# A change to a kernel

A Trainium2 kernel in raw Bass. Each change is traced through the code before it is run; then its result is given, and at the end why.

## The inputs

From the reference program:

~~~python
D_MODEL = 1024
BATCH = 1
SEQ = 256
DEPTH = 2
HEAD_DIM = 64
ROPE_THETA = 10000.0
NORM_EPS = 1e-6
QUERY_BLOCK = 128
A_Q_HEADS = 8
A_KV_HEADS = 2
A_WINDOW = 128
B_HEADS = 8
C_HEADS = 8
C_PATTERNS = ((128, 1), (512, 4), (2048, 16))
D_HEADS = 8
MOBA_BLOCK = 256
MOBA_TOPK = 3
MOBA_Q_CHUNK = 16
PEER_HEADS = 8
PEER_N_KEYS = 128
PEER_N_EXPERTS = PEER_N_KEYS * PEER_N_KEYS
PEER_TOPK = 16
PEER_D_KEY = 256
PEER_TOKEN_CHUNK = 128
N_EVEN = (DEPTH + 1) // 2
N_ODD = DEPTH // 2
AB_IN = (A_Q_HEADS + 2 * A_KV_HEADS + 3 * B_HEADS) * HEAD_DIM
AB_OUT = (A_Q_HEADS + B_HEADS) * HEAD_DIM
CD_IN = 3 * (C_HEADS + D_HEADS) * HEAD_DIM
CD_OUT = (C_HEADS + D_HEADS) * HEAD_DIM
kernel_name = 'hybrid_swa_stick_dilated_moba_peer'
_drawn_inputs = setup_inputs
def setup_inputs(seed: int = 0) -> dict:
    key = jax.random.key(seed)
    ks = jax.random.split(key, 21)
    D = D_MODEL
    def nrm(k, shape, scale):
        return jax.random.normal(k, shape, jnp.float32) * scale
    return {
        'x': nrm(ks[0], (BATCH, SEQ, D), 1.0),
        'c': nrm(ks[1], (BATCH, D), 1.0),
        'ada_w': nrm(ks[2], (DEPTH, D, 6 * D), 0.5 * D ** -0.5),
        'ada_b': nrm(ks[3], (DEPTH, 6 * D), 0.02),
        'norm_mix_g': 1.0 + nrm(ks[4], (DEPTH, D), 0.02),
        'norm_ffn_g': 1.0 + nrm(ks[5], (DEPTH, D), 0.02),
        'w_in_ab': nrm(ks[6], (N_EVEN, D, AB_IN), D ** -0.5),
        'w_out_ab': nrm(ks[7], (N_EVEN, AB_OUT, D), AB_OUT ** -0.5),
        'sinks_a': nrm(ks[8], (N_EVEN, A_Q_HEADS), 1.0),
        'qnorm_a': 1.0 + nrm(ks[9], (N_EVEN, HEAD_DIM), 0.02),
        'knorm_a': 1.0 + nrm(ks[10], (N_EVEN, HEAD_DIM), 0.02),
        'w_in_cd': nrm(ks[11], (N_ODD, D, CD_IN), D ** -0.5),
        'w_out_cd': nrm(ks[12], (N_ODD, CD_OUT, D), CD_OUT ** -0.5),
        'qnorm_c': 1.0 + nrm(ks[13], (N_ODD, HEAD_DIM), 0.02),
        'knorm_c': 1.0 + nrm(ks[14], (N_ODD, HEAD_DIM), 0.02),
        'qnorm_d': 1.0 + nrm(ks[15], (N_ODD, HEAD_DIM), 0.02),
        'knorm_d': 1.0 + nrm(ks[16], (N_ODD, HEAD_DIM), 0.02),
        'peer_wq': nrm(ks[17], (DEPTH, D, PEER_HEADS * PEER_D_KEY), D ** -0.5),
        'peer_subkeys': nrm(ks[18], (DEPTH, 2, PEER_N_KEYS, PEER_D_KEY // 2), (PEER_D_KEY // 2) ** -0.5),
        'peer_u': nrm(ks[19], (DEPTH, PEER_N_EXPERTS, D), D ** -0.5),
        'peer_v': nrm(ks[20], (DEPTH, PEER_N_EXPERTS, D), 1.0),
    }
def setup_inputs(seed=0):
    import zlib
    import numpy as np
    out = dict(_drawn_inputs(seed))
    spreads = {}
    factors = {'norm_mix_g': 2.89,
     'sinks_a': 4.446,
     'qnorm_a': 6.495,
     'knorm_a': 5.92,
     'qnorm_c': 8.0,
     'knorm_c': 8.0,
     'qnorm_d': 8.0,
     'knorm_d': 8.0}
    for name, (base, spread) in spreads.items():
        noise = np.random.default_rng([zlib.crc32(name.encode()), seed]).standard_normal(out[name].shape)
        drawn = base * np.exp(spread * noise) if base else spread * noise
        out[name] = jnp.asarray(drawn.astype(out[name].dtype))
    for name, factor in factors.items():
        out[name] = (out[name] * factor).astype(out[name].dtype)
    return out
~~~

## The kernel

This version passes the check below. Parts that the changes do not touch are left out, as marked.

~~~python
import numpy as np
from contextlib import ExitStack
import concourse.bass as bass
from concourse import mybir
F32 = mybir.dt.float32
F32R = mybir.dt.float32r
U32 = mybir.dt.uint32
ALU = mybir.AluOpType
ACT = mybir.ActivationFunctionType
AX = mybir.AxisListType.X
P = 128
T = 256
TILES = T // P
D = 1024
KC = D // P
HD = 64
NH = 8
LAYERS = 2
EPS = 1e-6
BIG = 1e30
SCALE = HD ** -0.5
TRI = 3 * P
NKEYS = 128
PHEADS = 8
TOPK = 16
NE = NKEYS * NKEYS
ROUTES = PHEADS * TOPK
U_STEP = 8
V_STEP = 4
V_PLAIN = 32
RING = 4
CONST = {}
# ... lines 33 to 38 left out
CONST_N = _at
def constants():
    c = np.zeros((P, CONST_N), np.float32)
    def put(name, a):
        c[:, CONST[name][0]:CONST[name][1]] = a
# ... lines 44 to 67 left out
def spread(a, axis, n):
    a = a.unsqueeze(axis)
    shape = list(a.shape)
    shape[axis] = n
    return a.to_broadcast(shape)
def trunk_kernel(nc, x, c, ada_w, ada_b, norm_mix_g, norm_ffn_g, w_in_ab, w_out_ab, sinks_a, qnorm_a,
# ... lines 74 to 76 left out
    with ctx:
        base = (nc.sbuf_base + 31) // 32 * 32
        KB = 1024
        def at(name, kb, shape, dt=F32):
            return nc.alloc_sbuf_tensor_at(name, [P] + shape, dt, offset=base + int(kb * KB))
        W = at("W", 0, [NKEYS, T])
# ... lines 83 to 108 left out
        ada = [at(f"ada{n}", kb, [KC, 512]) for n, kb in enumerate((172, 96, 112))]
        acc_a = at("acc_a", 192, [4, 512])
        acc_b = at("acc_b", 80, [8, 512])
        acc_1 = at("acc_1", 8, [12, 512])
        ada_1 = [at(f"ada_1_{n}", kb, [2048]) for n, kb in enumerate((0, 160))]
        h = at("h", 180, [TILES, D])
        g_mix = at("g_mix", 188, [D])
        g_ffn = at("g_ffn", 136, [D])
        tok = [at(f"tok{n}", 180 + 4 * n if n < 5 else 140, [TILES, 512]) for n in range(6)]
        hi = [at(f"hi{n}", kb, [D], F32R) for n, kb in enumerate((128, 192, 136, 140))]
        lo = [at(f"lo{n}", kb, [D], F32R) for n, kb in enumerate((132, 196))]
        S = at("S", 112, [TILES * PHEADS, 2, NKEYS])
        uT = [at(f"uT{n}", kb, [D]) for n, kb in enumerate((152, 188, 144, 148))]
        ring = [at("ring0", 156, [D])] + [at(f"ring{n}", 172 + 4 * n, [D]) for n in range(1, RING)]
        hT_hi = at("hT_hi", 160, [KC, T], F32R)
        hT_lo = at("hT_lo", 168, [KC, T], F32R)
        w_hi = [at(f"w_hi{n}", 144 + n, [T], F32R) for n in range(4)]
        w_lo = [at(f"w_lo{n}", 148 + n, [T], F32R) for n in range(4)]
        zeros = at("zeros", 152, [512], F32R)
        one_1 = at("one_1", 140, [4, 4, NKEYS])
        one_2 = at("one_2", 176, [4, 4, NKEYS])
        routes_T = at("routes_T", 136, [3, T])
        cols = {e: at(f"cols_{e}", 139 + 0.25 * n, [2, 16]) for n, e in enumerate(("dve", "act", "pool"))}
        gap = at("gap", 148, [4, 2, NKEYS])
        x_back = at("x_back", 64, [TILES, D])
        gate_b = at("gate_b", 72, [D])
        yg = at("yg", 180, [TILES, D])
        ident = at("ident", 200, [P])
        iota = at("iota", 200.5, [P])
        routes = at("routes", 201, [3, T])
        subk = at("subk", 201, [2, P])
        subk_T = at("subk_T", 202, [2, P])
        cond = at("cond", 203, [4, KC])
        silu = at("silu", 207.6875, [KC])
        gains = at("gains", 204, [4, HD])
        stat = at("stat", 207.625, [8])
        ssq = at("ssq", 205.125, [2, 64])
        sink = at("sink", 205.75, [8])
        smax = [at(f"smax{n}", 206 + n / 8, [3, 4, 2]) for n in range(2)]
        fix = at("fix", 204, [2, NKEYS])
        cut = at("cut", 205, [TOPK * TOPK])
# ... lines 150 to 154 left out
        ps = ctx.enter_context(nc.psum_tensor("ps", [P, 8, 512], F32))
        x_keep = nc.dram_tensor("x_keep", [TILES, P, D], F32, kind="Internal").ap()
        gate_keep = nc.dram_tensor("gate_keep", [1, D], F32, kind="Internal").ap()
        def sem(name):
            return ctx.enter_context(nc.semaphore(name))
        def k_(name):
            a, b = CONST[name]
            return cst[:, a:b]
        cst_in, x_in, out_sem = sem("tables_in"), sem("x_in"), sem("out_done")
        layer_done = sem("layer_done")
        COUNTS = dict(
            c_in=16, bias_a=16, bias_b=16, ada_1_b0=16, ada_1_b1=16, ada_1_b2=16, cst_in=16, ada_in0=32, ada_in1=80, ada_in2=80, ada_1_in0=192, ada_1_in1=192, w_in0=16, w_in1=16, w_in2=16,
            w_in3=16, w_in4=16, w_in5=0, w_out=16, g_mix=16, gains=48, g_ffn=16, subk=16, wq=64, x_kept=32,
            x_back=32, **{f"u_in{n}": NKEYS // RING * 64 for n in range(RING)},
            **{f"v_in{n}": NKEYS // RING * 16 for n in range(RING)},
            ada_sum=12, w_in_mult=20, mix_T=4, qk_turned=4, scores=4, p_turned=4, y=4, w_out_mult=2, subk_turned=1,
            ffn_T=4, qry=8, S_mult=8, u_mult=NKEYS + 4, routes_turned=1, gate_mult=T // 4 + 4,
            v_mult=NKEYS + 4, v_all=1,
            acc_zero=1, mix_lo=4, ada_1_used=3 * KC + 2, ada_used=12, mix_norm=2, ssq=1, roped=2, masked=4, p_ready=2, softplus=2, log_w=2, max=2, mixed=2, ffn_norm=2,
            x_read=1, ffn_lo=4, wq_lo=6, u_turned=NKEYS + RING, route_step=0, gate_in=1, routed=1, gated=T // 4 + 4,
            hot_dve=T // 4 + 4, cols_dve=T // 16, dve_held=0, zeros=1, v_lo=NKEYS + RING,
            c_exp=1, ada_done=12, w_in_hi=20, mix_rms=2, mix_hi=4, proj_out=10, qk_rms=1, qk_T=4, ln_done=2, pT=4, exp=2, y_out=4,
            subk_T=1, ffn_rms=2, ffn_hi=4, wq_hi=8, qry_out=8, S_out=8, u_gelu=NKEYS // 2 + 4, u_hi=NKEYS, act_held=0,
            hot_act=T // 4 + 4, cols_act=T // 16, gap=T // 16, gate_exp=1, routes_T=1, v_hi=NKEYS,
            acc_1_zero=3, acc_b_zero=1, w_in_lo=20, wq_lo_pool=2,
            u_lo=NKEYS + 4, hot_pool=T // 4 + 4, cols_pool=T // 16, pool_held=0)
        SEMS = {n: sem(n) for n in COUNTS}
        def w_in(l, n):
            return (w_in_cd_sb if l else w_in_ab_sb)[n][:, :, :]
        def acc(l, n):
            return acc_1[:, n, :] if l else acc_a[:, n, :] if n < 4 else acc_b[:, n - 4, :]
        def ada_bank(l, n):
            return 4 + n % 4 if l == 0 and n >= 4 else n % 4
        def ada_buf(n):
            buf = [n % 3 if n < 4 else 1 + n % 2 for n in range(12)]
            before = [m for m in range(n) if buf[m] == buf[n]]
            return buf[n], len(before), before[-1] if before else None
        def s(name):
            return SEMS[name]
        def after(name, l, count):
            return SEMS[name], count + COUNTS[name] * l if l else count
        chain = {n: sem(f"{n}_step") for n in ("dve", "act", "pool")}
        steps = {n: 0 for n in chain}
        def link(eng, name, ins):
            steps[name] += 1
            ins.then_inc(chain[name], 1)
            eng.wait_ge(chain[name], steps[name])
# ... lines 202 to 204 left out
        SETS = [[(0, 512), (512, 256), (1792, 512), (768, 512), (1280, 512)],
                [(0, 512), (512, 512), (1536, 512), (2048, 512), (1024, 512), (2560, 512)]]
        TOKEN_SETS = [3, 6]
        GROUPS = [2 * TOKEN_SETS[0] + 4, 2 * TOKEN_SETS[1]]
        PIECES = [[(n, u) for n in range(len(SETS[l])) for u in range(4)] for l in range(LAYERS)]
        ROOTS = [{13: 0}, {13: 0, 22: 1}]
        def piece(w, l, n, u):
            return w[:, 2 * u:2 * u + 2, :] if n < TOKEN_SETS[l] else w[:, :, P * u:P * u + P]
        def piece_hi(l, n, i):
            a = 2 if n < TOKEN_SETS[l] else KC
            m = SETS[l][n][1] if n < TOKEN_SETS[l] else P
            return w_in_hi[l][i % 2][:, 0:a * m].rearrange("p (a m) -> p a m", a=a)
        NORMS = [[(0, 0, 8, 0), (1, 0, 2, 1)],
                 [(0, 0, 8, 0), (1, 0, 8, 1), (2, 0, 8, 2), (3, 0, 8, 3)]]
        def perm(a):
            return a.rearrange("t (q c j) -> t c q j", q=4, c=KC)
        uv = peer_u.rearrange("l (g i j) (q d) -> l q j i g d", g=4, i=32, q=4)
        vv = peer_v.rearrange("l (i j) d -> l j i d", j=NKEYS)
        QT = [[(qk_T[0], qk_T[1]), (qk_T[2], qk_T[3])]] * 2
        def p_bank(q):
            return 0 if q == 3 else 4
        def v_at(l, q, i):
            if l == 0:
                return (1, P + HD * q) if q < 2 else (2, HD * (4 * (q - 2) + i))
            return (4 if q < 2 else 5, HD * (4 * (q % 2) + i))
        def pick(R, half, dst):
            eq = cand[:, :, :]
            R(nc.vector.tensor_tensor(eq, spread(topf[:, 2, :], 2, TOPK), spread(iota[:, 0:TOPK], 1, TOPK),
                                      ALU.is_equal))
            R(nc.vector.tensor_tensor(eq, eq, spread(topf[:, half, :], 1, TOPK), ALU.mult))
            R(nc.vector.tensor_reduce(dst, eq, AX, ALU.add))
        @block.sync
        def _(sp):
            sp.dma_start(cond[:, 0, :], c.rearrange("a (p c) -> p (a c)", c=KC)).then_inc(s("c_in"), 16)
            def load_ada(n):
                buf, _, last = ada_buf(n)
                if last is not None:
                    sp.wait_ge(*after("ada_used", 0, last + 1))
                sp.dma_start(ada[buf][:, :, :],
                             ada_w[0].rearrange("(p c) n -> p c n", c=KC)[:, :, 512 * n:512 * n + 512]
                             ).then_inc(s(f"ada_in{buf}"), 16)
# ... lines 246 to 257 left out
            for l in range(LAYERS):
                def load_w_in(n, l=l):
                    a, m = SETS[l][n]
                    sp.dma_start(w_in(l, n), w_in_l[l].rearrange("(p c) n -> p c n", c=KC)[:, :, a:a + m]
                                 ).then_inc(s(f"w_in{n}"), 16)
# ... lines 263 to 288 left out
                             ).then_inc(s("subk"), 16)
                sp.wait_ge(*after("y", l, 4))
                for q in range(4):
                    sp.dma_start(wq[32 * q:32 * q + 32, :, :],
                                 peer_wq[l, 256 * q:256 * q + 256, :].rearrange("(c j) n -> j c n", j=32)
                                 ).then_inc(s("wq"), 16)
                sp.wait_ge(*after("mixed", l, TILES))
                sp.wait_ge(*after("ada_done", l, 12))
                sp.dma_start(x_keep.rearrange("t p d -> p t d"), xs[:, :, :]).then_inc(s("x_kept"), 16)
                sp.dma_start(gate_keep, mod[0:1, 5, :]).then_inc(s("x_kept"), 16)
                sp.wait_ge(*after("x_kept", l, 32))
                sp.wait_ge(*after("ffn_lo", l, 4))
                sp.wait_ge(*after("x_read", l, 1))
                with sp.Fori(0, NKEYS // U_STEP) as it:
                    for b in range(U_STEP):
                        sp.wait_ge(*after("u_turned", l, it * U_STEP + (b + 1)))
                        for q in range(4):
                            sp.dma_start(ring[b % RING][32 * q:32 * q + 32, :].rearrange("i (g d) -> i g d", g=4),
                                         uv[l, q, bass.ds(it * U_STEP + b, 1)].rearrange("a i g d -> (a i) g d")
                                         ).then_inc(s(f"u_in{b % RING}"), 16)
                sp.wait_ge(*after("gated", l, T // 4 + 4))
                def load_v(blk, b):
                    sp.wait_ge(*after("v_lo", l, blk + 1))
                    sp.dma_start(ring[b][:, :], vv[l, bass.ds(blk, 1)].rearrange("a i d -> (a i) d")
                                 ).then_inc(s(f"v_in{b}"), 16)
                with sp.Fori(0, (V_PLAIN if l == 0 else NKEYS) // V_STEP) as it:
                    for b in range(V_STEP):
                        load_v(it * V_STEP + b, b)
                if l == 0:
                    def load_bias(third):
                        sp.wait_ge(*after("acc_1_zero", 0, third + 1))
                        sp.dma_start(acc_1[0:1, 4 * third:4 * third + 4, :],
                                     ada_b[1:2, 2048 * third:2048 * third + 2048].rearrange("a (m d) -> a m d", m=4)
                                     ).then_inc(s(f"ada_1_b{third}"), 16)
                    load_bias(0)
                    load_bias(1)
                    for third in range(3):
                        if third == 1:
                            load_bias(2)
                        with sp.Fori(0, KC // 2) as it:
                            for b in range(2 * V_STEP):
# ... lines 330 to 346 left out
        def _(pe):
            mm, tr = nc.tensor.matmul, nc.tensor.transpose
            pe.wait_ge(cst_in, 32)
            for l in range(LAYERS):
                pe.wait_ge(*after("cst_in", l, 16))
                def ada_sums(n0, n1):
                    for n in range(n0, n1):
                        if l == 0:
                            pe.wait_ge(*after("ada_used", 0, n + 1))
                        if n >= 4:
                            pe.wait_ge(*after("ada_done", l, n - 3))
                        mm(ps[:, ada_bank(l, n), :], k_("neg_ones"), acc(l, n), start=True, stop=True
                           ).then_inc(s("ada_sum"), 1)
# ... lines 360 to 402 left out
                def q_of(q, i):
                    e = 64 * (i % 2)
                    return (QT[l][q // 2][0][e:e + 64, 2 * (q % 2) + i // 2, :],
                            QT[l][q // 2][1][e:e + 64, 2 * (q % 2) + i // 2 if (l, q // 2) != (0, 0) else q % 2, :])
                def scores(q):
                    if q:
                        pe.wait_ge(*after("masked", l, q))
                    for i in range(4):
                        qq, kk = q_of(q, i)
                        if l == 0 and q >= 2:
                            mm(ps[:, i, 0:T], kk[:, 0:P], qq, start=True, stop=True)
                            last = mm(ps[:, i, T:TRI], kk[:, P:T], qq[:, P:T], start=True, stop=True)
                        else:
                            mm(ps[:, i, 0:P], qq[:, 0:P], kk[:, 0:P], start=True, stop=True)
                            last = mm(ps[:, i, P:TRI], qq[:, P:T], kk, start=True, stop=True)
                    last.then_inc(s("scores"), 1)
# ... lines 419 to 438 left out
                def times_v(q):
                    pe.wait_ge(*after("pT", l, q + 1))
                    if q == 3:
                        pe.wait_ge(*after("y_out", l, q))
                    for i in range(4):
                        e = 64 * (i % 2)
                        buf, col = v_at(l, q, i)
                        v = tok[buf]
                        mm(ps[e:e + 64, 4 + i // 2, 0:T], v[:, 0, col:col + HD], pT[:, i, 0:T], start=True, stop=False)
                        last = mm(ps[e:e + 64, 4 + i // 2, P:T], v[:, 1, col:col + HD], pT[:, i, T:TRI],
                                  start=False, stop=True)
                    last.then_inc(s("y"), 1)
# ... lines 451 to 475 left out
                    for half in range(2):
                        if t:
                            pe.wait_ge(*after("ffn_lo", l, half + 1))
                        for j in range(4):
                            last = tr(ps[:, 6 + half, P * j:P * j + P], hf[:, t, P * (4 * half + j):P * (4 * half + j) + P], ident[:, :])
                        last.then_inc(s("ffn_T"), 1)
                pe.wait_ge(*after("ffn_lo", l, 4))
                for g in range(PHEADS):
                    if g >= 4:
                        pe.wait_ge(*after("qry_out", l, g - 3))
                    pe.wait_ge(*after("wq_hi", l, g + 1))
                    pe.wait_ge(*(after("wq_lo_pool", l, g + 1) if g < 2 else after("wq_lo", l, g - 1)))
                    for j in range(2):
                        n = 0
                        for w, m in ((wq_hi, hT_hi), (wq_hi, hT_lo), (wq_lo, hT_hi)):
                            for k in range(KC):
                                last = mm(ps[:, g % 4, T * j:T * j + T], w[g % 2][:, k, P * j:P * j + P], m[:, k, :],
                                          start=n == 0, stop=n == 3 * KC - 1)
                                n += 1
                    last.then_inc(s("qry"), 1)
                pe.wait_ge(*after("qry_out", l, PHEADS))
                pe.wait_ge(*after("subk_T", l, 1))
                for n in range(8):
                    t, g = n // 4, n % 4
                    if n >= 4:
                        pe.wait_ge(*after("S_out", l, n - 3))
                    for j in range(4):
                        last = mm(ps[:, 4 + n % 4, P * j:P * j + P], qryT[:, 4 * g + j, P * t:P * t + P],
                                  subk_T[:, j % 2, :], start=True, stop=True)
                    last.then_inc(s("S_mult"), 1)
                pe.sem_inc(s("u_mult"), 4)
                with pe.Fori(0, NKEYS // U_STEP) as it:
                    for b in range(U_STEP):
                        dst = ps[:, (b // 2) % 4, T * (b % 2):T * (b % 2) + T]
                        if b % 2 == 0:
                            pe.wait_ge(*after("u_gelu", l, it * (U_STEP // 2) + (b // 2 + 1)))
                        pe.wait_ge(*after("u_hi", l, it * U_STEP + (b + 1)))
                        n = 0
                        for w, m in ((hi[b % 4], hT_hi), (hi[b % 4], hT_lo), (lo[b % 2], hT_hi)):
                            if w is lo[b % 2]:
                                pe.wait_ge(*after("u_lo", l, it * U_STEP + (b + 5)))
                            for k in range(KC):
                                last = mm(dst, w[:, P * k:P * k + P], m[:, k, :], start=n == 0, stop=n == 3 * KC - 1)
                                n += 1
                        last.then_inc(s("u_mult"), 1)
                pe.wait_ge(*after("routed", l, 1))
                pe.wait_ge(*after("u_gelu", l, NKEYS // 2 + 4))
                for a in range(3):
                    for t in range(TILES):
                        last = tr(ps[:, 4 + a, P * t:P * t + P], routes[:, a, P * t:P * t + P], ident[:, :])
                last.then_inc(s("routes_turned"), 1)
                pe.sem_inc(s("gate_mult"), 4)
                with pe.Fori(0, T // 16) as it:
                    for b in range(4):
                        pe.wait_ge(*after("gated", l, it * 4 + (b + 1)))
                        pe.wait_ge(*after("hot_dve", l, it * 4 + (b + 5)))
                        pe.wait_ge(*after("hot_pool", l, it * 4 + (b + 5)))
                        pe.wait_ge(*after("hot_act", l, it * 4 + (b + 5)))
                        for k in range(4):
                            last = mm(ps[:, b, P * k:P * k + P], one_1[:, b, k, :], one_2[:, b, k, :],
                                      start=True, stop=True)
                        last.then_inc(s("gate_mult"), 1)
                pe.wait_ge(*after("zeros", l, 1))
                for g in range(4):
                    last = mm(ps[:, 4 + g, :], zeros[:, 0:P], zeros[:, :], start=True, stop=False)
                pe.sem_inc(s("v_mult"), 4)
                with pe.Fori(0, NKEYS // V_STEP) as it:
                    for b in range(V_STEP):
                        pe.wait_ge(*after("v_hi", l, it * V_STEP + (b + 1)))
                        pe.wait_ge(*after("v_lo", l, it * V_STEP + (b + 1 + RING)))
                        for w, v in ((w_hi[b], hi[b]), (w_lo[b], hi[b]), (w_hi[b], lo[b % 2])):
                            for g in range(4):
# ... lines 548 to 555 left out
        def _(dve):
            V = nc.vector
            L = lambda ins: link(dve, "dve", ins)
            for l in range(LAYERS):
                if l:
                    dve.wait_ge(layer_done, l)
                def ada_products(n0, n1):
                    for n in range(n0, n1):
                        buf, use, _ = ada_buf(n)
                        dve.wait_ge(*after(f"ada_in{buf}", 0, 16 * (use + 1)))
                        for k in range(KC):
                            ins = V.scalar_tensor_tensor(acc(0, n), ada[buf][:, k, :], silu[:, k:k + 1], acc(0, n),
                                                         ALU.mult, ALU.add)
                            if k < KC - 1:
                                L(ins)
                        ins.then_inc(s("ada_used"), 1)
# ... lines 572 to 582 left out
                def gain_of(gain, gain_in, scale):
                    dve.wait_ge(*after(gain_in, l, 16))
                    L(V.scalar_tensor_tensor(gain[:, :], mod[:, scale, :], 1.0, gain[:, :], ALU.add, ALU.mult))
                def norm(t, gain, shift, mid, add, done, rms):
                    dve.wait_ge(*after(rms, l, t + 1))
                    L(V.reciprocal(stat[:, 4 + t:5 + t], stat[:, 2 + t:3 + t]))
                    L(V.scalar_tensor_tensor(mid[:, t, :], xs[:, t, :], stat[:, 4 + t:5 + t], gain[:, :],
                                             ALU.mult, ALU.mult))
                    add(t, mod[:, shift, :]).then_inc(done, 1)
                def add_mix(t, shift):
                    return V.tensor_tensor(h[:, t, :], h[:, t, :], shift, ALU.add)
                def add_ffn(t, shift):
                    return V.tensor_tensor(hf[:, t, :].rearrange("p (c q j) -> p q c j", c=KC, q=4),
                                           yg[:, t, :].rearrange("p (q c j) -> p q c j", c=KC, q=4),
                                           shift.rearrange("p (q c j) -> p q c j", c=KC, q=4), ALU.add)
# ... lines 598 to 726 left out
                    dve.wait_ge(*after("w_out_mult", l, t + 1))
                    y = ps[:, 2 * t:2 * t + 2, :]
                    L(V.tensor_tensor(yg[:, t, :], y.rearrange("p a n -> p (a n)"), mod[:, 2, :], ALU.mult))
                    L(V.tensor_tensor(xs[:, t, :], xs[:, t, :], yg[:, t, :], ALU.add))
                    V.tensor_copy(stat[:, 5:6], stat[:, 5:6]).then_inc(s("mixed"), 1)
                    norm(t, g_ffn, 3, yg, add_ffn, s("ffn_norm"), "ffn_rms")
                V.tensor_copy(stat[:, 0:1], stat[:, 0:1]).then_inc(s("x_read"), 1)
                for t in range(TILES):
                    for half_ in range(2):
                        dve.wait_ge(*after("ffn_hi", l, 2 * t + half_ + 1))
                        V.tensor_tensor(hT_lo[:, 4 * half_:4 * half_ + 4, P * t:P * t + P],
                                        ps[:, 6 + half_, :].rearrange("p (c t) -> p c t", c=4),
                                        hT_hi[:, 4 * half_:4 * half_ + 4, P * t:P * t + P],
                                        ALU.subtract).then_inc(s("ffn_lo"), 1)
                dve.sem_inc(s("u_turned"), RING)
                for g in range(2, PHEADS):
                    dve.wait_ge(*after("wq_hi", l, g + 1))
                    dve.wait_ge(*after("qry", l, g - 1))
                    V.tensor_tensor(wq_lo[g % 2][:, :, :], wq[:, :, 2 * P * g:2 * P * g + 2 * P],
                                    wq_hi[g % 2][:, :, :], ALU.subtract).then_inc(s("wq_lo"), 1)
                dve.wait_ge(*after("S_out", l, 8))
                dve.wait_ge(*after("x_kept", l, 32))
                with dve.Fori(0, NKEYS // U_STEP) as it:
                    def turn(b):
                        dve.wait_ge(*after(f"u_in{b % RING}", l, it * (U_STEP // RING * 64) + 64 * (b // RING + 1)))
                        dve.wait_ge(*after("u_lo", l, it * U_STEP + (b + 1)))
                        V.transpose(uT[b % 4][:, :], ring[b % RING][:, :]).then_inc(s("u_turned"), 1)
                    rs = s("route_step")
                    n_ = [0]
                    def R(ins):
                        n_[0] += 1
                        ins.then_inc(rs, 1)
                        dve.wait_ge(rs, n_[0])
                    def top16(src, spare, vals, idx):
                        R(V.max(vals[:, 0:8], src))
                        V.max_index(idx[:, 0:8], vals[:, 0:8], src)
                        R(V.match_replace(spare, vals[:, 0:8], src, -3e38))
                        R(V.max(vals[:, 8:16], spare))
                        R(V.max_index(idx[:, 8:16], vals[:, 8:16], spare))
                    R(V.tensor_copy(fix[:, :, :], S[:, bass.ds(it, 1), :, :].rearrange("p a h n -> p (a h) n")))
                    turn(0)
                    top16(fix[:, 0, :], cut[:, 0:NKEYS], topv[:, 0, :], topi[:, 0, :])
                    turn(1)
                    top16(fix[:, 1, :], cut[:, 0:NKEYS], topv[:, 1, :], topi[:, 1, :])
                    turn(2)
                    R(V.tensor_tensor(cand[:, :, :], spread(topv[:, 0, :], 2, TOPK), spread(topv[:, 1, :], 1, TOPK),
                                      ALU.add))
                    flat = cand[:, :, :].rearrange("p a b -> p (a b)")
                    top16(flat, cut[:, :], topv[:, 2, :], topi[:, 2, :])
                    turn(3)
                    V.tensor_copy(topf[:, 0:2, :], topi[:, 0:2, :])
                    R(V.tensor_scalar(topb[:, :], topi[:, 2, :], 4, None, ALU.logical_shift_right))
                    R(V.tensor_copy(topf[:, 2, :], topb[:, :]))
                    pick(R, 0, routes[:, 0, bass.ds(it * TOPK, TOPK)])
                    turn(4)
                    R(V.tensor_scalar(topb[:, :], topi[:, 2, :], 15, None, ALU.bitwise_and))
                    R(V.tensor_copy(topf[:, 2, :], topb[:, :]))
                    pick(R, 1, routes[:, 1, bass.ds(it * TOPK, TOPK)])
                    turn(5)
                    R(V.tensor_copy(routes[:, 2, bass.ds(it * TOPK, TOPK)], topv[:, 2, :]))
                    turn(6)
                    turn(7)
                    dve.sem_clear(rs)
                gt = routes[:, 2, :].rearrange("p (n k) -> p n k", k=TOPK)
                gs = cut[:, 0:T].rearrange("p (n k) -> p n k", k=TOPK)
                L(V.tensor_tensor(gs, gt, spread(gt[:, :, 0], 2, TOPK), ALU.subtract))
                V.tensor_copy(cand[:, 0, :], gs[:, :, 0]).then_inc(s("gate_in"), 1)
                dve.wait_ge(*after("gate_exp", l, 1))
                L(V.tensor_reduce(topf[:, 0, :], gs, AX, ALU.add))
                L(V.reciprocal(topf[:, 1, :], topf[:, 0, :]))
                V.tensor_tensor(gt, gs, spread(topf[:, 1, :], 2, TOPK), ALU.mult).then_inc(s("routed"), 1)
                dve.wait_ge(*after("routes_T", l, 1))
                dve.sem_inc(s("gated"), 4)
                dve.sem_inc(s("hot_dve"), 4)
                def take(it, d):
                    dve.wait_ge(*after("hot_dve", l, it * 4 + (4 * d + 4)))
                    dve.sem_inc(s("dve_held"), 1)
                    V.tensor_copy(cols["dve"][:, :, :], routes_T[:, 1:3, bass.ds(it * 16 + 16 * d, 16)]
                                  ).then_inc(s("cols_dve"), 1)
                    dve.wait_ge(*after("cols_dve", l, it + (d + 1)))
                def rows(it, d, b):
                    dve.wait_ge(*after("gate_mult", l, it * 4 + (4 * d + b + 1)))
                    if b % 2 == 0:
                        c = cols["dve"][:, :, 4 * b:4 * b + 1]
                        V.tensor_scalar(one_2[:, b, 0, :], iota[:, :], c[:, 0, :], c[:, 1, :],
                                        ALU.is_equal, ALU.mult)
                    V.tensor_tensor(one_1[:, b, :, :], spread(iota[:, :], 1, 4),
                                    spread(routes_T[:, 0, bass.ds(it * 16 + (16 * d + 4 * b), 4)], 2, NKEYS),
                                    ALU.is_equal).then_inc(s("hot_dve"), 1)
                def times(it, b):
                    dve.wait_ge(*after("gate_mult", l, it * 4 + (b + 5)))
                    w = W[:, :, bass.ds(it * 16 + 4 * b, 4)].rearrange("p j t -> p t j")
                    V.tensor_tensor(w, w, ps[:, b, :].rearrange("p (t j) -> p t j", t=4),
                                    ALU.mult).then_inc(s("gated"), 1)
                def gate_turn(it, last):
                    rows(it, 0, 2)
                    times(it, 0)
                    rows(it, 0, 3)
                    times(it, 1)
                    if not last:
                        take(it, 1)
                        rows(it, 1, 0)
                    times(it, 2)
                    if not last:
                        rows(it, 1, 1)
                    times(it, 3)
                take(0, 0)
                rows(0, 0, 0)
                rows(0, 0, 1)
                with dve.Fori(0, T // 16 - 1) as it:
                    gate_turn(it, False)
                gate_turn(T // 16 - 1, True)
                dve.wait_ge(*after("gated", l, T // 4 + 4))
                V.memset(zeros[:, :].bitcast(F32), 0.0).then_inc(s("zeros"), 1)
                dve.sem_inc(s("v_lo"), RING)
                def split_v(blk, b):
                    dve.wait_ge(*after("v_hi", l, blk + 1))
                    V.tensor_tensor(w_lo[b][:, :], W[:, bass.ds(blk, 1), :].rearrange("p a t -> p (a t)"),
                                    w_hi[b][:, :], ALU.subtract)
                    dve.wait_ge(*after("v_mult", l, blk + 3))
                    V.tensor_tensor(lo[b % 2][:, :], ring[b][:, :], hi[b][:, :],
                                    ALU.subtract).then_inc(s("v_lo"), 1)
                with dve.Fori(0, (V_PLAIN if l == 0 else NKEYS) // V_STEP) as it:
                    for b in range(V_STEP):
                        split_v(it * V_STEP + b, b)
                if l == 0:
                    dve.sem_inc(s("ada_1_used"), 2)
                    for third in range(3):
                        dve.wait_ge(*after(f"ada_1_b{third}", 0, 16))
                        a1 = acc_1[:, 4 * third:4 * third + 4, :].rearrange("p m n -> p (m n)")
                        with dve.Fori(0, KC // 2) as it:
                            for b in range(2 * V_STEP):
                                split_v(it * 2 * V_STEP + (V_PLAIN + 2 * V_STEP * (KC // 2) * third + b), b % V_STEP)
                                if b % V_STEP == 1:
                                    r = b // V_STEP
# ... lines 862 to 873 left out
        def _(act):
            A = nc.scalar.activation
            L = lambda ins: link(act, "act", ins)
            for l in range(LAYERS):
# ... lines 878 to 880 left out
                def ada_out(n0, n1):
                    for n in range(n0, n1):
                        act.wait_ge(*after("ada_sum", l, n + 1))
                        A(mod[:, n // 2, 512 * (n % 2):512 * (n % 2) + 512], ps[:, ada_bank(l, n), :], ACT.Copy,
                          scale=-1.0).then_inc(s("ada_done"), 1)
                def rms(t, dst, done):
                    L(A(dst[:, t, :], xs[:, t, :], ACT.Square, accum_out=stat[:, t:t + 1]))
                    L(A(stat[:, 2 + t:3 + t], stat[:, t:t + 1], ACT.Copy, scale=1.0 / D, bias=EPS))
                    A(stat[:, 2 + t:3 + t], stat[:, 2 + t:3 + t], ACT.Sqrt).then_inc(done, 1)
                ada_out(0, 4)
# ... lines 891 to 898 left out
                def w_in_part(i):
                    n, u = PIECES[l][i]
                    if u == 0:
                        act.wait_ge(*after(f"w_in{n}", l, 16))
                    if i >= 2:
                        act.wait_ge(*after("w_in_mult", l, i - 1))
                    A(piece_hi(l, n, i), piece(w_in(l, n), l, n, u), ACT.Copy).then_inc(s("w_in_hi"), 1)
                if l:
                    w_in_part(0)
                    w_in_part(1)
                for n in range(4):
                    act.wait_ge(*after("mix_T", l, n + 1))
                    t, half = n // 2, n % 2
                    A(mix_hi[:, 4 * half:4 * half + 4, P * t:P * t + P],
                      ps[:, 4 + n, :].rearrange("p (c t) -> p c t", c=4), ACT.Copy).then_inc(s("mix_hi"), 1)
                def proj_out(i):
                    n, u = PIECES[l][i]
                    act.wait_ge(*after("w_in_mult", l, i + 1))
                    if n < TOKEN_SETS[l]:
                        m = SETS[l][n][1]
                        for t in range(2 if u == 3 else 0):
                            A(tok[n][:, t, 0:m], ps[:, (2 * n + t) % 8, 0:m], ACT.Copy).then_inc(s("proj_out"), 1)
                    elif u % 2:
                        A(qk_T[n - 1][:, u - 1:u + 1, :], ps[:, (2 * n + u // 2) % 8, :].rearrange("p (a t) -> p a t", a=2),
                          ACT.Copy, scale=SCALE if n == 3 else 1.0).then_inc(s("proj_out"), 1)
                last = len(PIECES[l])
                for i in range(2 * l, last + 2):
# ... lines 926 to 929 left out
                    if i in ROOTS[l]:
                        pair = ROOTS[l][i]
                        c0, c1 = 32 * pair, 32 * pair + (20 if l == 0 else 32)
                        act.wait_ge(*after("ssq", l, pair + 1))
                        L(A(ssq[:, 1, c0:c1], ssq[:, 0, c0:c1], ACT.Copy, scale=1.0 / HD, bias=EPS))
                        A(ssq[:, 1, c0:c1], ssq[:, 1, c0:c1], ACT.Sqrt).then_inc(s("qk_rms"), 1)
                for n, (_, _, heads, _) in enumerate(NORMS[l]):
                    for t in range(TILES):
                        act.wait_ge(*after("qk_turned", l, 2 * n + t + 1))
                        w = heads * HD // P if heads == 8 else 2
                        A(qk_T[n][:, 0:w, P * t:P * t + P],
                          ps[:, (2 * n + t) % 4, 0:P * w].rearrange("p (a t) -> p a t", a=w),
                          ACT.Copy).then_inc(s("qk_T"), 1)
                def exps(q):
                    buf, top = sc[q % 2], smax[q % 2]
# ... lines 945 to 962 left out
                for q in range(4):
# ... lines 964 to 969 left out
                    else:
                        act.wait_ge(*after("p_turned", l, q + 1))
                        A(pT[:, :, :], ps[:, p_bank(q):p_bank(q) + 4, 0:TRI], ACT.Copy).then_inc(s("pT"), 1)
                    if q < 3 and not early:
                        exps(q + 1)
                    act.wait_ge(*after("y", l, q + 1))
                    A(yT[:, 2 * q:2 * q + 2, :], ps[:, 4:6, 0:T], ACT.Copy).then_inc(s("y_out"), 1)
                if l == 0:
                    ada_out(4, 12)
                def wq_part(g):
                    A(wq_hi[g % 2][:, :, :], wq[:, :, 2 * P * g:2 * P * g + 2 * P], ACT.Copy).then_inc(s("wq_hi"), 1)
                act.wait_ge(*after("mixed", l, 1))
                rms(0, hf, s("ffn_rms"))
                act.wait_ge(*after("w_out_mult", l, TILES))
                act.wait_ge(*after("wq", l, 64))
                wq_part(0)
                act.wait_ge(*after("mixed", l, TILES))
                rms(1, hf, s("ffn_rms"))
                for n in range(4):
                    act.wait_ge(*after("ffn_T", l, n + 1))
                    t, half = n // 2, n % 2
                    src = ps[:, 6 + half, :].rearrange("p (c t) -> p c t", c=4)
                    A(hT_hi[:, 4 * half:4 * half + 4, P * t:P * t + P], src, ACT.Copy).then_inc(s("ffn_hi"), 1)
                wq_part(1)
                act.wait_ge(*after("subk_turned", l, 1))
                A(subk_T[:, :, :], ps[:, 4, 0:2 * P].rearrange("p (a n) -> p a n", a=2), ACT.Copy
                  ).then_inc(s("subk_T"), 1)
                for g in range(PHEADS):
                    act.wait_ge(*after("qry", l, g + 1))
                    if g < PHEADS - 2:
                        wq_part(g + 2)
                    A(qryT[:, 2 * g:2 * g + 2, :], ps[:, g % 4, :].rearrange("p (a t) -> p a t", a=2),
                      ACT.Copy).then_inc(s("qry_out"), 1)
                for n in range(8):
                    act.wait_ge(*after("S_mult", l, n + 1))
                    A(S[:, 2 * n:2 * n + 2, :, :], ps[:, 4 + n % 4, :].rearrange("p (a h n) -> p a h n", a=2, h=2),
                      ACT.Copy).then_inc(s("S_out"), 1)
                act.wait_ge(*after("x_kept", l, 32))
                act.sem_inc(s("u_gelu"), 4)
                def u_hi(it, b):
                    act.wait_ge(*after("u_turned", l, it * U_STEP + (b + 1 + RING)))
                    act.wait_ge(*after("u_mult", l, it * U_STEP + (b + 1)))
                    A(hi[b % 4][:, :].rearrange("p (c g i) -> p c g i", c=KC, g=4),
                      uT[b % 4][:, :].rearrange("p (g c i) -> p c g i", g=4, c=KC), ACT.Copy
                      ).then_inc(s("u_hi"), 1)
                def gelu(it, pair):
                    act.wait_ge(*after("u_mult", l, it * U_STEP + (2 * pair + 6)))
                    act.sem_inc(s("act_held"), 1)
                    A(W[:, bass.ds(it * U_STEP + 2 * pair, 2), :],
                      ps[:, pair, :].rearrange("p (a t) -> p a t", a=2), ACT.Gelu).then_inc(s("u_gelu"), 1)
                def turn(it, last):
                    for b in range(3, U_STEP + 3):
                        if b < U_STEP or not last:
                            u_hi(it, b)
                        if b % 2:
                            gelu(it, b // 2 - 1)
                for b in range(3):
                    u_hi(0, b)
                with act.Fori(0, NKEYS // U_STEP - 1) as it:
                    turn(it, False)
                turn(NKEYS // U_STEP - 1, True)
                act.wait_ge(*after("gate_in", l, 1))
                A(cut[:, 0:T], cut[:, 0:T], ACT.Exp).then_inc(s("gate_exp"), 1)
                act.wait_ge(*after("routes_turned", l, 1))
                A(routes_T[:, :, :], ps[:, 4:7, 0:T], ACT.Copy).then_inc(s("routes_T"), 1)
                act.wait_ge(*after("routes_T", l, 1))
                act.sem_inc(s("hot_act"), 4)
                with act.Fori(0, T // 16) as it:
                    act.wait_ge(*after("hot_act", l, it * 4 + 4))
                    act.sem_inc(s("act_held"), 1)
                    A(cols["act"][:, 0, :], routes_T[:, 1, bass.ds(it * 16, 16)], ACT.Copy, scale=-1.0)
                    A(cols["act"][:, 1, :], routes_T[:, 2, bass.ds(it * 16, 16)], ACT.Copy).then_inc(s("cols_act"), 1)
                    act.wait_ge(*after("cols_act", l, it + 1))
                    for b in range(4):
                        for k in range(2):
                            n = 4 * b + 1 + k
                            last = A(gap[:, b, k, :], iota[:, :], ACT.Abs, bias=cols["act"][:, 0, n:n + 1])
                    last.then_inc(s("gap"), 1)
                    for b in range(4):
                        act.wait_ge(*after("gate_mult", l, it * 4 + (b + 1)))
                        act.sem_inc(s("act_held"), 1)
                        if b == 0:
                            act.wait_ge(*after("gap", l, it + 1))
                            act.sem_inc(s("act_held"), 1)
                        for k in range(2):
                            n = 4 * b + 1 + k
                            last = A(one_2[:, b, 1 + k, :], gap[:, b, k, :], ACT.Relu,
                                     bias=cols["act"][:, 1, n:n + 1], scale=-BIG)
                        last.then_inc(s("hot_act"), 1)
                act.wait_ge(*after("gated", l, T // 4 + 4))
                with act.Fori(0, NKEYS // V_STEP) as it:
                    for b in range(V_STEP):
                        act.wait_ge(*after("v_mult", l, it * V_STEP + (b + 1)))
                        act.sem_inc(s("act_held"), 1)
                        A(w_hi[b][:, :], W[:, bass.ds(it * V_STEP + b, 1), :].rearrange("p a t -> p (a t)"),
                          ACT.Copy)
                        act.wait_ge(*after(f"v_in{b % RING}", l, it * 16 + 16))
                        A(hi[b][:, :], ring[b % RING][:, :], ACT.Copy).then_inc(s("v_hi"), 1)
        @block.gpsimd
        def _(pool):
            nc.gpsimd.memset(acc_b[:, :, :], 0.0).then_inc(s("acc_b_zero"), 1)
            for l in range(LAYERS):
# ... lines 1072 to 1077 left out
                for g in range(2):
                    pool.wait_ge(*after("wq_hi", l, g + 1))
                    nc.gpsimd.tensor_tensor(wq_lo[g][:, :, :], wq[:, :, 2 * P * g:2 * P * g + 2 * P],
                                            wq_hi[g][:, :, :], ALU.subtract).then_inc(s("wq_lo_pool"), 1)
                pool.wait_ge(*after("x_kept", l, 32))
                pool.sem_inc(s("u_lo"), 4)
                with pool.Fori(0, NKEYS // U_STEP) as it:
                    for b in range(U_STEP):
                        pool.wait_ge(*after("u_mult", l, it * U_STEP + (b + 3)))
                        pool.wait_ge(*after("u_hi", l, it * U_STEP + (b + 1)))
                        nc.gpsimd.tensor_tensor(
                            lo[b % 2][:, :].rearrange("p (c g i) -> p c g i", c=KC, g=4),
# ... lines 1090 to 1092 left out
                pool.wait_ge(*after("routes_T", l, 1))
                pool.sem_inc(s("hot_pool"), 4)
                with pool.Fori(0, T // 16) as it:
                    pool.wait_ge(*after("hot_pool", l, it * 4 + 4))
                    pool.sem_inc(s("pool_held"), 1)
                    nc.gpsimd.tensor_copy(cols["pool"][:, :, :], routes_T[:, 1:3, bass.ds(it * 16, 16)]
                                          ).then_inc(s("cols_pool"), 1)
                    pool.wait_ge(*after("cols_pool", l, it + 1))
                    pool.sem_inc(s("pool_held"), 1)
                    for b in range(4):
                        pool.wait_ge(*after("gate_mult", l, it * 4 + (b + 1)))
                        pool.sem_inc(s("pool_held"), 1)
                        for k in (0, 3) if b % 2 else (3,):
                            c = cols["pool"][:, :, 4 * b + k:4 * b + k + 1]
                            last = nc.gpsimd.tensor_scalar(one_2[:, b, k, :], iota[:, :], c[:, 0, :], c[:, 1, :],
                                                           ALU.is_equal, ALU.mult)
                        last.then_inc(s("hot_pool"), 1)
                if l == 0:
                    for third in range(3):
                        pool.wait_ge(*after("v_lo", 0, 16 + 8 * third + RING))
                        nc.gpsimd.memset(acc_1[:, 4 * third:4 * third + 4, :], 0.0).then_inc(s("acc_1_zero"), 1)
_INS = ['x', 'c', 'ada_w', 'ada_b', 'norm_mix_g', 'norm_ffn_g', 'w_in_ab', 'w_out_ab', 'sinks_a', 'qnorm_a',
        'knorm_a', 'w_in_cd', 'w_out_cd', 'qnorm_c', 'knorm_c', 'qnorm_d', 'knorm_d', 'peer_wq',
        'peer_subkeys', 'peer_u', 'peer_v']
def kernel(**inputs):
# ... lines 1118 to 1121 left out
    for name in _INS:
        a = np.ascontiguousarray(inputs[name])
        arrays[f"in_{name}"] = a
        args.append(nc.dram_tensor(f"in_{name}", a.shape, mybir.dt.from_np(a.dtype), kind="ExternalInput").ap())
    arrays["const"] = constants()
    args.append(nc.dram_tensor("const", (P, CONST_N), F32, kind="ExternalInput").ap())
    args.append(nc.dram_tensor("out", (1, T, D), F32, kind="ExternalOutput").ap())
# ... lines 1129 to 1132 left out
~~~

## The check

Each version is built for the chip and then run in the instruction-level simulator with its race detector on. The run must end, and the outputs must be finite and agree with the reference within bounds. A version can fail by a data race, a semaphore race, a deadlock, NaN or inf, wrong values, a read of memory that it has not written, or a refusal by the build. The simulator fills memory that was never written with NaN and refuses most reads of bytes that still belong to an earlier tile.

## Change 1, to the kernel above

~~~diff
--- before.py
+++ after.py
@@ -126,7 +126,7 @@
         w_lo = [at(f"w_lo{n}", 148 + n, [T], F32R) for n in range(4)]
         zeros = at("zeros", 152, [512], F32R)
         one_1 = at("one_1", 140, [4, 4, NKEYS])
-        one_2 = at("one_2", 176, [4, 4, NKEYS])
+        one_2 = at("one_2", 160, [4, 4, NKEYS])
         routes_T = at("routes_T", 136, [3, T])
         cols = {e: at(f"cols_{e}", 139 + 0.25 * n, [2, 16]) for n, e in enumerate(("dve", "act", "pool"))}
         gap = at("gap", 148, [4, 2, NKEYS])
@@ -306,7 +306,6 @@
                             sp.dma_start(ring[b % RING][32 * q:32 * q + 32, :].rearrange("i (g d) -> i g d", g=4),
                                          uv[l, q, bass.ds(it * U_STEP + b, 1)].rearrange("a i g d -> (a i) g d")
                                          ).then_inc(s(f"u_in{b % RING}"), 16)
-                sp.wait_ge(*after("gated", l, T // 4 + 4))
                 def load_v(blk, b):
                     sp.wait_ge(*after("v_lo", l, blk + 1))
                     sp.dma_start(ring[b][:, :], vv[l, bass.ds(blk, 1)].rearrange("a i d -> (a i) d")
@@ -787,6 +786,7 @@
                     turn(6)
                     turn(7)
                     dve.sem_clear(rs)
+                dve.sem_inc(s("v_lo"), RING)
                 gt = routes[:, 2, :].rearrange("p (n k) -> p n k", k=TOPK)
                 gs = cut[:, 0:T].rearrange("p (n k) -> p n k", k=TOPK)
                 L(V.tensor_tensor(gs, gt, spread(gt[:, :, 0], 2, TOPK), ALU.subtract))
@@ -838,7 +838,6 @@
                 gate_turn(T // 16 - 1, True)
                 dve.wait_ge(*after("gated", l, T // 4 + 4))
                 V.memset(zeros[:, :].bitcast(F32), 0.0).then_inc(s("zeros"), 1)
-                dve.sem_inc(s("v_lo"), RING)
                 def split_v(blk, b):
                     dve.wait_ge(*after("v_hi", l, blk + 1))
                     V.tensor_tensor(w_lo[b][:, :], W[:, bass.ds(blk, 1), :].rearrange("p a t -> p (a t)"),
~~~

### Trace

1. The diff, in order.
- `one_2` moves from 176 to 160 KiB. Its size is 4·4·128·4 = 8 KiB, so it now covers 160–168 instead of 176–184.
- SP loses `sp.wait_ge(*after("gated", l, T // 4 + 4))` before `load_v`.
- DVE gains `dve.sem_inc(s("v_lo"), RING)` straight after the routing loop, before the gate softmax.
- DVE loses the same increment after the `zeros` memset.

2. Who else owns 160–168 KiB? In the printed lines, `hT_hi` is [8, 256] in 4 bytes, 8 KiB at 160, and `ada_1_1` is [2048], 8 KiB at 160. `hT_hi` is last read by the u matmuls. Before the route transposes PE waits `u_gelu >= 68`, which needs every `u_mult`. `routes_turned` follows, then ACT's `routes_T`, and every writer of `one_2` waits for `routes_T`. The last read of `hT_hi` is closed by that chain.

3. Can `ada_1_1` be filled while gate matmuls still read `one_2`? Its loads come after the 32 plain blocks on SP. Block 31 waits `v_lo >= 32`, so 28 real `split_v` increments besides the preset 4. DVE reaches `split_v` only after `gated >= 68`, and each `times` there waited for its gate matmul. The refill is ordered, whatever the omitted SP lines add.

4. Does the v prefetch now hit a gate buffer? The ring lies at 156–160, 176–180, 180–184 and 184–188. Gate tensors are `routes_T` 136–139, `cols` 139–139.75, `one_1` 140–148, `gap` 148–152, `zeros` 152–154, `one_2` 160–168 and `W` 0–128. None meets the ring. Tensors carried over from the u phase already coexisted with this ring there.

5. Semaphore totals. `v_lo` still gets 4 + 128 = 132 per layer, matching `v_lo=NKEYS + RING`. Blocks 0–3 wait for 1, 2, 3, 4, all met by the preset; block 4 waits for 5, met by `split_v(0)`; block 127 waits for 128, met by `split_v(123)`. PE's `b + 1 + RING` starts at 5. In layer 1 the first wait is 133, after 132 from layer 0. The counts agree and no deadlock appears: ACT takes block 0 only after `gated`, but `load_v(4)` simply blocks until then.

6. Who was the last reader of the ring before v lands? `turn(b)` does `V.transpose(uT[b % 4][:, :], ring[b % RING][:, :]).then_inc(s("u_turned"), 1)`. With the preset 4, SP's final u load, block 127, waits `u_turned >= 128`, so only blocks 0–123 are known turned. Blocks 124–127, in rings 0–3, are turned in the last DVE trip by `turn(4)` to `turn(7)`. SP has no further `u_turned` wait.

7. Does the moved increment cover those four? After `turn(4)` several `R(...)` calls wait on later DVE instructions, and after `turn(5)` there is one `R`; since the DVE queue is FIFO, rings 0 and 1 are covered. After `turn(6)` and `turn(7)` come only `dve.sem_clear(rs)`, the loop branch and `dve.sem_inc(s("v_lo"), RING)`. No wait lies between.

8. Is a standalone `sem_inc` a completion signal? The Trainium skill's PSUM page says sequencer-only instructions wait for earlier ones to be dispatched, not completed, and that the increment belongs on the producing instruction. So `v_lo` can reach 4 while the transposes of `ring[2]` and `ring[3]` still run. `load_v(2, 2)` and `load_v(3, 3)` then write those 4 KiB rows by DMA. The 128×1024 transpose of `turn(7)` is the most exposed.

9. Does anything else hold SP? Its wait for `gated` is gone. The old increment stood behind `gated >= 68`, itself behind the routing `u_gelu` and `u_turned` chain, so all transposes were finished. Now SP's last ordering with DVE is `u_turned >= 128` and the preset. DMA start latency may hide the overlap, but it is not an order.

10. Remaining places: v data for `hi` is still guarded by `v_in`, and `split_v` reads the ring after `v_hi`. The `zeros` memset still waits for `gated`. These close.

11. Ranking: the one fault is the unordered pair of the DVE read of `ring[2]`/`ring[3]` in the last `turn(6)`/`turn(7)` and the SP write of v blocks 2 and 3. A race detector working by ordering would report it in layer 0. The remaining doubt is whether the simulator counts the trailing `sem_inc` as following those transposes. The forecast is a data race.

Verdict before the run: it fails with a data race (chance of passing: 27 in 100).

### Result

The version failed with a data race.

~~~text
RaceCondition: Single-core race (core 0)
WRITE(ring2_134) without proper synchronization with prior op READ(ring2_134) which is DVE instruction #778, but this WRITE is only synchronized with DVE instructions through #777. The current op is SDMA packets on HWDGE queue of SP (qSPDynamicHW) engines 0,1,2,3,4,5,6,7,8,9,10,11,12,13,14,15 (#551 on engine 0).
Prior Instruction I-4570 : DVE StreamTranspose wait:S[u_lo]>=R[DVE_tmp_4567] out=[dt.float32@uT2_130_set:[[1024, 128], [1, 1024]]] in=[dt.float32@ring2_134_set:[[1024, 128], [1, 1024]]]  update:S[u_turned]++1
Current Instruction I-459 :  SP DMACopy out=[dt.float32@ring2_134_set:[[1024, 128], [1, 1024]], R64[SP_bcreg0_lo:SP_bcreg0_hi]] in=[dt.float32@in_peer_v_set:R[SP_tmp_457][[131072, 128], [1, 1024]], R64[SP_bcreg0_lo:SP_bcreg0_hi]] queue=qSPDynamicHW mode=Copy oob_is_err=True cce_op=AluOpType.bypass single_packet=False ant_dge_precooked=True  update:S[v_in2]+=16
~~~

## Trying a fix

Steps 7 and 8 found this fault. DVE #778, the `StreamTranspose` from `ring2` to `uT2`, is `turn(6)`; `DMACopy` I-459, raising `v_in2`, is `load_v` of block 2. Ordering through #777 stops just before `turn(6)`. The early preset needs completion of both trailing transposes.

~~~diff
--- before.py
+++ after.py
@@ -787,4 +787,5 @@
                     turn(7)
                     dve.sem_clear(rs)
+                dve.wait_ge(*after("u_turned", l, NKEYS + RING))
                 dve.sem_inc(s("v_lo"), RING)
                 gt = routes[:, 2, :].rearrange("p (n k) -> p n k", k=TOPK)
~~~

Each layer gives `u_turned` 4 preset plus 128 transpose increments, so 132 (264 by layer 1) requires `turn(6)` and `turn(7)` to finish before the preset lets SP load. All those increments precede the wait on DVE, so no deadlock arises, and totals stay unchanged. The remaining risk is the prefetch or moved `one_2` meeting a buffer used in left-out lines; the printed layout and orders show no such clash. Chance of passing: 90 in 100.

The patched version passed the check.

The run confirms that the added wait removes the reported race and that no second fault shows; the patched version was not run on a chip. The patch cures the fault and keeps both the early prefetch and the moved `one_2`. Blocks 0 and 1, whose ring slots were already covered, now also wait for the last two transposes. The remark on buffers in left-out lines stays a reservation; the printed lines show no other place to mend.

## Why change 1 failed

The deciding rule is in the Trainium skill's PSUM page: an increment on a sequencer-only instruction follows the dispatch of earlier engine instructions, not their completion. Before the change, the preset and SP's first v load both stood behind `gated >= 68`, which follows `u_gelu`, hence `u_hi`, hence every `u_turned`. A chip has no order here either: the DMA could overwrite u rows before they are transposed.

The trace in hindsight. The forecast was right, and by the real cause. Steps 6 to 8 decided it, and they hold in their conclusion. Step 7's "No wait lies between" is too strong for `turn(6)`: `turn(7)` first waits for `u_in3` and `u_lo`, but those counts cover only transposes up to block 123.

Step 4 has a false end: "`cols` 139–139.75". Each is 2·16·4 = 128 bytes and the last starts at 139.5, so the end is 139.625; nothing overlaps.

Step 3 leans on left-out SP lines for the `ada_1` loads. Step 9's "DMA start latency may hide the overlap" is a guess. Step 11's doubt is settled: the trailing increment does not count as following the transpose. The message does not name its pair on `ring[3]`.

To carry over. When a prefetch's preset increment is moved earlier, list the last reader of every buffer slot and check that the refill is ordered after that reader's completion. A wait on the reader's own semaphore, or, for a compute reader, on the increment of a later compute instruction of the same in-order engine, before the increment does this, and so does such a wait in the refilling engine; a standalone `sem_inc` alone covers only dispatch.
